# A change to a kernel

A Trainium2 kernel in raw Bass. Each change is traced through the code before it is run; then its result is given, and at the end why.

## The inputs

From the reference program:

~~~python
D_MODEL = 1024
BATCH = 1
SEQ = 512
DEPTH = 2
HEAD_DIM = 64
Q_BLOCK = 128
EPS = 1e-6
NEG_INF = -1e30
A_HEADS = 8
A_PATTERNS = ((128, 1), (512, 4), (2048, 16))
B_HEADS = 4
B_DK = 64
B_DV = 128
B_GATE_RANK = 16
B_GATE_TAU = 16.0
B_CHUNK = 64
C_HEADS = 8
C_KV_HEADS = 2
C_WINDOW = 128
D_HEADS = 8
D_Q_RANK = 384
D_KV_RANK = 256
D_NOPE = 64
D_ROPE = 32
D_V = 64
ROPE_BASE = 10000.0
D_FF = -(-8 * D_MODEL // (3 * 256)) * 256
L0_IN_SIZES = (A_HEADS * HEAD_DIM, A_HEADS * HEAD_DIM, A_HEADS * HEAD_DIM,
               B_HEADS * B_DK, B_HEADS * B_DK, B_HEADS * B_DV, B_HEADS * B_DV, B_GATE_RANK)
L0_IN = sum(L0_IN_SIZES)
L0_MIX = A_HEADS * HEAD_DIM + B_HEADS * B_DV
L1_IN_SIZES = (C_HEADS * HEAD_DIM, C_KV_HEADS * HEAD_DIM, C_KV_HEADS * HEAD_DIM,
               D_Q_RANK, D_KV_RANK, D_ROPE)
L1_IN = sum(L1_IN_SIZES)
L1_MIX = C_HEADS * HEAD_DIM + D_HEADS * D_V
N_EVEN = (DEPTH + 1) // 2
N_ODD = DEPTH // 2
GRID_W = 64
CTX_LEN = 256
N_MIXERS = 2
def setup_inputs(seed=0):
    out = dict(first_inputs(seed))
    for name, value in second_inputs(seed + 1).items():
        if name != "x":
            out[name + "_2"] = value
    return out
def setup_inputs(seed=0):
    import zlib
    import numpy as np
    out = dict(_drawn_inputs(seed))
    spreads = {}
    factors = {'norm_ffn_post': 3.097,
     'gla_norm': 3.304,
     'mla_q_norm': 8.0,
     'mla_kv_norm': 7.469,
     'ctx_2': 2.899,
     'c_ctx_2': 3.631,
     'norm1_g_2': 2.757,
     'norm2_g_2': 3.103,
     'ga_b_in_2': 8.0,
     'ga_ln_g_2': 8.0,
     'ga_ln_b_2': 8.0,
     'ga_b_s_2': 5.233,
     'ga_b_out_2': 8.0,
     'rw_w1_2': 8.0,
     'rw_w2_2': 8.0,
     'rw_a0_2': 3.274,
     'rw_a1_2': 6.447,
     'rw_a2_2': 6.36,
     'rw_k_k_2': 172.128,
     'rw_k_a_2': 2.945,
     'rw_ln_g_2': 6.78,
     'rw_ln_b_2': 62.059,
     'moe_b_grp_2': 8.0,
     'moe_b_exp_2': 8.0,
     'swa_sinks': 24.155}
    for name, (base, spread) in spreads.items():
        noise = np.random.default_rng([zlib.crc32(name.encode()), seed]).standard_normal(out[name].shape)
        drawn = base * np.exp(spread * noise) if base else spread * noise
        out[name] = jnp.asarray(drawn.astype(out[name].dtype))
    for name, factor in factors.items():
        out[name] = (out[name] * factor).astype(out[name].dtype)
    return out
~~~

## The kernel

This version passes the check below. Parts that the changes do not touch are left out, as marked.

~~~python
import math
from contextlib import ExitStack
import numpy as np
import concourse.bass as bass
from concourse import mybir
F32 = mybir.dt.float32
F32R = mybir.dt.float32r
I32 = mybir.dt.int32
ACT = mybir.ActivationFunctionType
ALU = mybir.AluOpType
AX = mybir.AxisListType
P = 128
D = 1024
# ... lines 14 to 21 left out
class Stage:
    zeroed = []
# ... lines 24 to 29 left out
    def sb(self, name, shape, dt=F32):
        return self.stack.enter_context(self.nc.sbuf_tensor(f"{self.name}_{name}", shape, dt))
    def ps(self, name, shape, dt=F32):
        return self.stack.enter_context(self.nc.psum_tensor(f"{self.name}_{name}", shape, dt))
    def sem(self, name):
        s = self.nc.alloc_semaphore(f"{self.name}_{name}")
        self.sems.append(s)
        return s
    def block(self):
        return self.nc.Block()
    def __exit__(self, *exc):
        self.stack.close()
        if exc[0] is None:
            for s in Stage.zeroed:
# ... lines 44 to 46 left out
            Stage.zeroed = self.sems
def twice(x):
    return x.rearrange("p (o n) -> p o n", o=1).broadcast_to([x.shape[0], 2, x.shape[1]])
class Chain:
    def __init__(self, eng, sem, base=0):
        self.eng, self.sem, self.base, self.n = eng, sem, base, 0
# ... lines 53 to 62 left out
def project(nc, name, hT, n_tok, jobs, const=None, parts=None, mix=None):
    with Stage(nc, name) as st:
# ... lines 65 to 76 left out
        stored, mixed = st.sem("stored"), st.sem("mixed")
# ... lines 78 to 99 left out
        with st.block() as block:
            @block.sync
            def _(sp):
                def store(c):
# ... lines 104 to 107 left out
                    for dst, src in jobs[c].get("stores", ()):
                        sp.dma_start(dst, src).then_inc(stored, 16)
# ... lines 110 to 129 left out
                if n_stores:
                    sp.wait_ge(stored, 16 * n_stores)
# ... lines 132 to 179 left out
def project_split(nc, name, hT, n_tok, jobs, const=None, parts=None, mix=None):
    RAW = 4
    with Stage(nc, name) as st:
# ... lines 183 to 192 left out
        stored, mixed = st.sem("stored"), st.sem("mixed")
# ... lines 194 to 216 left out
        with st.block() as block:
            @block.sync
            def _(sp):
                def store(c):
# ... lines 221 to 224 left out
                    for dst, src in jobs[c].get("stores", ()):
                        sp.dma_start(dst, src).then_inc(stored, 16)
# ... lines 227 to 234 left out
                if n_stores:
                    sp.wait_ge(stored, 16 * n_stores)
# ... lines 237 to 304 left out
def copy_to(dest, columns=None):
    def epi(which, engine, chain, j, n0, ps):
        ps = ps[:, 0:columns or ps.shape[1]]
        if which == "act":
            return engine.activation(dest(j, n0), ps, ACT.Copy)
        return engine.tensor_copy(dest(j, n0), ps)
    return epi
def norm_transpose(nc, name, S, tiles, hT, cols=None, rows=None, h_dram=None, scaled=True, lo=None):
    T = len(tiles)
# ... lines 314 to 316 left out
    with Stage(nc, name) as st:
# ... lines 318 to 327 left out
        stored = [st.sem("stored0"), st.sem("stored1")]
# ... lines 329 to 352 left out
        with st.block() as block:
# ... lines 354 to 365 left out
            def _(dve):
# ... lines 367 to 370 left out
                def make(t):
                    if t >= 2:
                        dve.wait_ge(turned, (t - 1) * halves)
                        if h_dram is not None:
                            dve.wait_ge(stored[t % 2], 16 * (t // 2))
# ... lines 376 to 411 left out
            if h_dram is not None:
                @block.sync
                def _(sp):
                    for t in range(T):
                        sp.wait_ge(xn_ready, t + 1)
                        sp.dma_start(h_dram[t * P:(t + 1) * P, :], xn[t % 2][:]).then_inc(stored[t % 2], 16)
                    for u in range(min(2, T)):
                        sp.wait_ge(stored[u], 16 * ((T - u + 1) // 2))
def residual_norm(nc, name, S, y, x_tiles, gain_row):
    T = len(x_tiles)
# ... lines 422 to 462 left out
def attention(nc, name, S, qT, kT, v, out, heads, dh, scale, back, group=1, slope0=None, rel=None, extra=None,
              causal=None, sinks=None):
    W = 4 * P
    with Stage(nc, name) as st:
# ... lines 467 to 474 left out
        logits = [st.sb(f"logits{b}", [P, W]) for b in range(2)]
# ... lines 476 to 490 left out
        stored = [st.sem(f"stored{u}") for u in range(2)]
# ... lines 492 to 497 left out
        with st.block() as block:
            @block.sync
            def _(sp):
# ... lines 501 to 505 left out
                def load(h, u):
                    hk = h // group if group > 1 else h
                    sp.dma_start(q[u][:], qT[bass.ds(h, 1), :, :].rearrange("a d t -> (a d) t")).then_inc(head_loaded[u], 16)
                    sp.dma_start(k[u][:], kT[bass.ds(hk, 1), :, :].rearrange("a d t -> (a d) t")).then_inc(head_loaded[u], 16)
                    sp.dma_start(vv[u][:], v.rearrange("(t p) c -> p t c", p=P)[:, :, bass.ds(hk * HD, HD)]).then_inc(head_loaded[u], 16)
                    if sinks is not None:
                        sp.dma_start(sink[u][:], sinks[bass.ds(h, 1)].partition_broadcast(P)).then_inc(head_loaded[u], 16)
                def store(h, u):
                    sp.wait_ge(out_scaled, h * NT + NT + AHEAD)
                    sp.dma_start(out.rearrange("(t p) c -> p t c", p=P)[:, :, bass.ds(h * HD, HD)], o[u][:]).then_inc(stored[u], 16)
                load(0, 0)
                load(1, 1)
                with sp.Fori(0, heads // 2 - 1) as i:
                    for u in range(2):
                        store(2 * i + u, u)
                        sp.wait_ge(stored[u], 16 * i + 16)
                        load(2 * i + 2 + u, u)
                for u in range(2):
                    store(heads - 2 + u, u)
                    sp.wait_ge(stored[u], 16 * (heads // 2))
            @block.tensor
            def _(pe):
                pe.sem_inc(scores_ready, AHEAD)
                pe.sem_inc(turned, AHEAD)
                pe.sem_inc(out_ready, AHEAD)
# ... lines 531 to 563 left out
            def _(act):
                act.sem_inc(probs_ready, AHEAD)
                with act.Fori(0, heads // 2) as i:
                    for u in range(2):
                        for b in range(NT):
# ... lines 569 to 574 left out
                            act.activation(probs[b % 2][:, 0:w], logits[b % 2][:, 0:w], ACT.Exp, bias=negtop[b % 2][:],
                                           accum_out=den[b % 2][:]).then_inc(probs_ready, 1)
            @block.vector
            def _(dve):
                dve.sem_inc(max_ready, AHEAD)
                dve.sem_inc(turned_copied, AHEAD)
                dve.sem_inc(out_scaled, AHEAD)
# ... lines 582 to 588 left out
                def biggest(n, u, b, steps):
# ... lines 590 to 592 left out
                    dve.sem_inc(unit_begun, 1)
                    steps.step(nc.vector.tensor_tensor_reduce(out=logits[b % 2][:, 0:w], in0=ps_s[b % 2][:, 0:w], in1=bias[u][:, W - w:W],
# ... lines 595 to 632 left out
def attention_tables():
# ... lines 634 to 638 left out
    return {
# ... lines 640 to 642 left out
        "zero_extra": np.zeros((P, 4 * P), f),
# ... lines 644 to 646 left out
def gla_decay(nc, name, S, z, log_a):
    width = z.shape[1] * z.shape[2]
    with Stage(nc, name) as st:
        t1, t2 = st.sb("t1", [P, width]), st.sb("t2", [P, width])
        act_step, dve_step, stored = st.sem("act_step"), st.sem("dve_step"), st.sem("stored")
        zf = z[:].rearrange("p t c -> p (t c)")
        with st.block() as block:
# ... lines 654 to 666 left out
            def _(sp):
                sp.wait_ge(dve_step, 2)
                sp.dma_start(log_a.rearrange("(t p) c -> p t c", p=P), t1[:].rearrange("p (t c) -> p t c", t=NT)).then_inc(stored, 16)
                sp.wait_ge(stored, 16)
def gla(nc, name, S, qT, kT, v, r, log_a, tri, norm_row, out, col0):
    NC = SEQ // B_CHUNK
    with Stage(nc, name) as st:
# ... lines 674 to 689 left out
        const_loaded, loaded, stored = st.sem("const_loaded"), [st.sem(f"loaded{u}") for u in range(2)], st.sem("stored")
# ... lines 691 to 696 left out
        with st.block() as block:
            @block.sync
            def _(sp):
                sp.dma_start(trit[:], tri).then_inc(const_loaded, 16)
                sp.dma_start(normt[:], norm_row.partition_broadcast(P)).then_inc(const_loaded, 16)
                def load(h, u):
                    for dst, src in ((qs, qT), (ks, kT)):
                        sp.dma_start(dst[u][:], src[bass.ds(h, 1), :, :].rearrange("a d t -> (a d) t")).then_inc(loaded[u], 16)
                    for dst, src, w in ((vts, v, B_DV), (rts, r, B_DV), (las, log_a, B_DK)):
                        sp.dma_start(dst[u][:], src.rearrange("(t p) c -> p t c", p=P)[:, :, bass.ds(h * w, w)]).then_inc(loaded[u], 16)
                load(0, 0)
                load(1, 1)
                sp.sem_inc(o_free, 1)
                def finish(h, u):
                    sp.wait_ge(dve_step, h * V + V)
                    sp.sem_inc(inputs_free, 1)
                    sp.dma_start(out.rearrange("(t p) c -> p t c", p=P)[:, :, bass.ds(h * B_DV + col0, B_DV)], o[:]).then_inc(stored, 16)
                def release(h):
                    sp.wait_ge(stored, 16 * h + 16)
                    sp.sem_inc(o_free, 1)
# ... lines 717 to 725 left out
            def _(pe):
                pe.wait_ge(const_loaded, 32)
                with pe.Fori(0, B_HEADS // 2) as i:
                    for u in range(2):
# ... lines 730 to 742 left out
                        pe.sem_inc(pe_passed, 1)
# ... lines 744 to 778 left out
            def _(dve):
                dve.wait_ge(const_loaded, 32)
                with dve.Fori(0, B_HEADS // 2) as i:
                    for u in range(2):
# ... lines 783 to 788 left out
                        steps.mark(nc.vector.tensor_tensor(chunks(mid), c3, c3[:, :, B_CHUNK // 2 - 1:B_CHUNK // 2].broadcast_to([B_DK, NC, B_CHUNK]), ALU.subtract))
                        steps.step(nc.vector.tensor_tensor(chunks(last), c3[:, :, B_CHUNK - 1:B_CHUNK].broadcast_to([B_DK, NC, B_CHUNK]), c3, ALU.subtract))
# ... lines 791 to 795 left out
                        steps.mark(nc.vector.tensor_tensor(att[:], p_att[:], trit[:].rearrange("s (a c) -> s a c", a=1).broadcast_to([P, NT, P]), ALU.mult))
# ... lines 797 to 818 left out
def swiglu_up(nc, name, h_hi, h_lo, w_gate_up, guT, cond, ada_w, ada, spare):
    AC = ada_w.shape[1] // (FT + 2)
    assert AC * (FT + 2) == ada_w.shape[1]
    with Stage(nc, name) as st:
# ... lines 823 to 835 left out
        with st.block() as block:
            @block.sync
            def _(sp):
                def load(s):
                    sp.dma_start(w[:], w_gate_up[bass.ds(s, 1)].rearrange("a p g k f -> (a p) g k f")).then_inc(loaded, 16)
                def load_ada(c, u):
                    sp.dma_start(ada_buf[u], ada_w[:, bass.ds(c * AC, AC)].rearrange("(k p) n -> p k n", p=P)).then_inc(ada_loaded[u], 16)
# ... lines 843 to 857 left out
            def _(pe):
                pe.sem_inc(up_ready, AHEAD)
# ... lines 860 to 897 left out
            def _(dve):
                dve.sem_inc(multiplied, AHEAD)
                def ada_terms(c, u, k0):
                    dve.wait_ge(ada_loaded[u], 16 * k0 + 16)
                    for n in range(TERMS):
                        k, which = n // 2, n % 2
                        dst, src = ada[:, which, bass.ds(c * AC, AC)], ada_buf[u][:, k, :]
# ... lines 905 to 911 left out
                    dve.sem_inc(ada_done, 1)
                for u in range(2):
                    ada_terms(u, u, 0)
                with dve.Fori(0, FT // 2) as i:
                    for u in range(2):
# ... lines 917 to 919 left out
                        nc.vector.tensor_tensor(guT[:, bass.ds(s, 1), :].rearrange("p a t -> p (a t)"), sg[u][:], p_u[u][:], ALU.mult).then_inc(multiplied, 1)
# ... lines 921 to 929 left out
def mla_heads(nc, name, S, q, kv, k_rope, cos, sin, qT_d, kT_d, v_d):
    half = D_ROPE // 2
    HQ = D_NOPE + D_ROPE
    with Stage(nc, name) as st:
# ... lines 934 to 942 left out
        stored, v_stored = [st.sem(f"stored{b}") for b in range(4)], st.sem("v_stored")
# ... lines 944 to 948 left out
        with st.block() as block:
            @block.sync
            def _(sp):
# ... lines 952 to 955 left out
                for g in range(G):
                    sp.wait_ge(emptied[g % 2], g // 2 + 1)
                    dst = qT_d if g < D_HEADS else kT_d
                    sp.dma_start(dst[g % D_HEADS], outT[g % 4][:]).then_inc(stored[g % 4], 16)
                for b in range(4):
                    sp.wait_ge(stored[b], 16 * (G // 4))
# ... lines 962 to 966 left out
            def empty(which, engine, eng, g):
                eng.wait_ge(turned, g + 1)
                if g >= 4:
                    eng.wait_ge(stored[g % 4], 16 * (g // 4))
# ... lines 971 to 975 left out
            def _(dve):
                steps = Chain(dve, dve_step)
                dve.wait_ge(loaded, 32)
                for t in range(NT):
                    x1, x2 = q4[:, t, :, D_NOPE:D_NOPE + half], q4[:, t, :, D_NOPE + half:HQ]
                    c = ct[:, t:t + 1, :].broadcast_to([P, D_HEADS, half])
                    s = sn[:, t:t + 1, :].broadcast_to([P, D_HEADS, half])
# ... lines 983 to 994 left out
                for t in range(NT):
                    steps.mark(nc.vector.tensor_copy(kk[:, t, :, D_NOPE:HQ], kp[:, t:t + 1, :].broadcast_to([P, D_HEADS, D_ROPE])))
# ... lines 997 to 1050 left out
def first_block(nc, S, a, x_tiles, hT, mods):
# ... lines 1052 to 1062 left out
    with ExitStack() as mem:
        def sb(n, shape):
            return mem.enter_context(nc.sbuf_tensor(n, shape, F32))
# ... lines 1066 to 1091 left out
    with ExitStack() as mem:
        def sb(n, shape):
            return mem.enter_context(nc.sbuf_tensor(n, shape, F32))
# ... lines 1095 to 1133 left out
def modulation(nc, name, S, ada, bias_cols, gcol, cols, mods):
    N = N_MOD * KD
    with Stage(nc, name) as st:
# ... lines 1137 to 1140 left out
        summed, biased, turned, copied, dve_step, stored = (st.sem(n) for n in ("summed", "biased", "turned", "copied", "dve_step", "stored"))
        with st.block() as block:
# ... lines 1143 to 1168 left out
            def _(sp):
                for w in range(2):
                    sp.wait_ge(copied, w + 1)
                    sp.dma_start(mods[w].rearrange("(k p) -> k p", p=P), rows[w][:]).then_inc(stored, 16)
                sp.wait_ge(stored, 32)
# ... lines 1174 to 1229 left out
                    steps.mark(nc.vector.bn_aggr(mv[:], stats[:].rearrange("p b s -> p (b s)")))
                    steps.wait()
                    nc.vector.tensor_scalar(variance[:], mv[:, 1:2], 1.0, None, ALU.mult).then_inc(var_ready, 1)
                    dve.wait_ge(rms_ready, t + 1)
                    steps.step(nc.vector.reciprocal(rstd[:], rms[:]))
                    steps.step(nc.vector.tensor_scalar(v[:, t, :], v[:, t, :], mv[:, 0:1], rstd[:, 0:1], ALU.subtract, ALU.mult))
                    steps.step(nc.vector.tensor_tensor(v[:, t, :], v[:, t, :], gain[:], ALU.mult))
                    nc.vector.tensor_tensor(v[:, t, :], v[:, t, :], shift[:], ALU.add).then_inc(normed, 1)
                    if t:
                        gate(t - 1)
                gate(NA - 1)
            @block.scalar
            def _(act):
                for t in range(NA):
                    act.wait_ge(var_ready, t + 1)
                    nc.scalar.activation(rms[:], variance[:], ACT.Sqrt, bias=S.eps[:, 1:2]).then_inc(rms_ready, 1)
            @block.tensor
            def _(pe):
                pe.wait_ge(loaded, 64)
                for t in range(NA):
                    pe.wait_ge(normed, t + 1)
                    for q in range(4):
                        n = 4 * t + q
                        if n >= 8:
                            pe.wait_ge(emptied, n - 7)
                        for g in range(4):
                            gg = 4 * q + g
                            nc.tensor.matmul(banks[n % 8][:, g, :], v[:, t, gg * P:(gg + 1) * P], ws[:, gg, :], start=True, stop=False)
                            mm = nc.tensor.matmul(banks[n % 8][:, g, :], S.ones[0:1, :], bs[0:1, gg, :], start=False, stop=True)
                        mm.then_inc(mixed, 1)
UNIT = 64
SPILL_PAIRS = (12, 8)
BASE_PAIRS = N_EXP // 2
RING = 6
def route(nc, name, S, logits, T, spill_pairs, a, dest, weight, table, experts):
    n_pairs = BASE_PAIRS + spill_pairs
    n_spill = 2 * spill_pairs
    M = 2 * T - 1
    with Stage(nc, name) as st:
        def sb(n, shape, dt=F32):
            return st.sb(n, shape, dt)
        rank4, rank8 = sb("rank4", [P, 4]), sb("rank8", [P, 8])
        before, column = sb("before", [P, P]), sb("column", [P, 1])
        tokens, zeros = sb("tokens", [P, T], I32), sb("zeros", [P, n_pairs], I32)
        gm, gsum, gtop = sb("gm", [P, T]), sb("gsum", [P, T]), sb("gtop", [P, T])
        gd, ge, gs, goh = (sb(n, [P, T, 4]) for n in ("gd", "ge", "gs", "goh"))
        part = sb("part", [P, T, 4, 8])
        el, el2, sc1 = sb("el", [P, T, 8]), sb("el2", [P, T, 8]), sb("sc1", [P, T, 8])
        oh = [sb(f"oh{n}", [P, T, 8]) for n in range(2)]
        top = [sb(f"top{n}", [P, T]) for n in range(2)]
        first = sb("first", [P, T])
        diff, ediff, den, share = sb("diff", [P, T]), sb("ediff", [P, T]), sb("den", [P, T]), sb("share", [P, T])
        E = [sb(f"E{n}", [P, T, 4, 8]) for n in range(2)]
        both = sb("both", [P, T, N_EXP])
        steps_of, base, spill = sb("steps", [P, M]), sb("base", [P, N_EXP]), sb("spill", [P, N_EXP])
        over = sb("over", [P, N_EXP, M])
        counts, blocks, ends, starts = sb("counts", [P, N_EXP]), sb("blocks", [P, N_EXP]), sb("ends", [P, N_EXP]), sb("starts", [P, N_EXP])
        place, late, picked = sb("place", [P, T, N_EXP]), sb("late", [P, T, N_EXP]), sb("picked", [P, T, N_EXP])
        destf = sb("destf", [P, 2, T])
        past, owner, owner_i = sb("past", [P, N_EXP]), sb("owner", [P, 1]), sb("owner_i", [P, 1], I32)
        evens, begun = sb("evens", [P, spill_pairs]), sb("begun", [P, spill_pairs])
        pairs, pairs_i = sb("pairs", [P, 1]), sb("pairs_i", [P, 1], I32)
        p_pos, p_cnt = st.ps("p_pos", [P, T, N_EXP]), st.ps("p_cnt", [P, N_EXP])
        loaded, dve_step, exp_ready, counted = st.sem("loaded"), st.sem("dve_step"), st.sem("exp_ready"), st.sem("counted")
        stored, cleared, table_cleared = st.sem("stored"), st.sem("cleared"), st.sem("table_cleared")
        rank_ready, shifted, differed, placed, owned = (st.sem(n) for n in ("both_ready", "shifted", "differed", "placed", "owned"))
        scattered = S.scattered
        def bc(x, n):
            return x.rearrange("p (t o) -> p t o", o=1).broadcast_to([P, T, n])
        def table_row(x, n):
            return x.rearrange("p (o n) -> p o n", o=1).broadcast_to([P, T, n])
        consts = ((rank4, a["rank8"][:, 4:8]), (rank8, a["rank8"]), (before, a["before"]), (column, a["column"]),
                  (tokens, a["token_ids"][:, 0:T]), (evens, a["evens"][:, 0:spill_pairs]),
                  (steps_of, a["unit_steps"][:, 0:M]), (base, a["unit_base"]), (spill, a["unit_spill"]))
        LOADED = 16 * len(consts)
        with st.block() as block:
            @block.sync
            def _(sp):
                for dst, src in consts:
                    sp.dma_start(dst[:], src).then_inc(loaded, 16)
                sp.wait_ge(cleared, 1)
                sp.dma_start(table.rearrange("(p b) o -> p (b o)", p=P), zeros[:]).then_inc(table_cleared, 16)
                sp.wait_ge(owned, 1)
                sp.dma_start(experts[0:n_spill].rearrange("(p o) -> p o", o=1), owner_i[0:n_spill, :]).then_inc(stored, 16)
                sp.dma_start(experts[n_spill:n_spill + 1].rearrange("(p o) -> p o", o=1), pairs_i[0:1, :]).then_inc(stored, 16)
                sp.wait_ge(stored, 32)
            @block.gpsimd
            def _(pool):
                nc.gpsimd.memset(zeros[:], 0).then_inc(cleared, 1)
                pool.wait_ge(placed, 1)
                pool.wait_ge(table_cleared, 16)
                pool.wait_ge(loaded, LOADED)
                for n in range(2):
                    for t in range(T):
                        pool.indirect_dma_start(table, bass.IndirectOffsetOnAxis(dest[:, n, t:t + 1], 0), tokens[:, t:t + 1], None).then_inc(scattered, 16)
                pool.wait_ge(scattered, 16 * 2 * T)
            @block.scalar
            def _(act):
                act.wait_ge(shifted, 1)
                nc.scalar.activation(ge[:], gd[:], ACT.Exp).then_inc(exp_ready, 1)
                act.wait_ge(differed, 1)
                nc.scalar.activation(ediff[:], diff[:], ACT.Exp).then_inc(exp_ready, 1)
            @block.tensor
            def _(pe):
                pe.wait_ge(loaded, LOADED)
                pe.wait_ge(rank_ready, 1)
                for t in range(T):
                    for t2 in range(t + 1):
                        nc.tensor.matmul(p_pos[:, t, :], before[:] if t2 == t else S.ones[:], both[:, t2, :], start=(t2 == 0), stop=(t2 == t))
                for t in range(T):
                    mm = nc.tensor.matmul(p_cnt[:], S.ones[:], both[:, t, :], start=(t == 0), stop=(t == T - 1))
                mm.then_inc(counted, 1)
            @block.vector
            def _(dve):
                c = Chain(dve, dve_step)
                V = nc.vector
                dve.wait_ge(loaded, LOADED)
                gl = logits[:, :, 0:4]
                c.step(V.tensor_reduce(gm[:], gl, AX.X, ALU.max))
                V.tensor_tensor(gd[:], gl, bc(gm[:], 4), ALU.subtract).then_inc(shifted, 1)
                dve.wait_ge(exp_ready, 1)
                c.mark(V.tensor_reduce(gsum[:], ge[:], AX.X, ALU.add))
                c.step(V.tensor_scalar(gs[:], gd[:], 0.0, None, ALU.is_ge))
                c.step(V.tensor_tensor(gs[:], gs[:], table_row(rank4[:], 4), ALU.mult))
                c.step(V.tensor_reduce(gtop[:], gs[:], AX.X, ALU.max))
                c.step(V.tensor_tensor(goh[:], gs[:], bc(gtop[:], 4), ALU.is_equal))
                goh8 = goh[:].rearrange("p t (g o) -> p t g o", o=1).broadcast_to([P, T, 4, 8])
                c.step(V.tensor_tensor(part[:], logits[:, :, 4:36].rearrange("p t (g e) -> p t g e", g=4), goh8, ALU.mult))
# ... lines 1358 to 1360 left out
                for n, src in enumerate((el, el2)):
# ... lines 1362 to 1368 left out
                    for t in range(T):
                        c.mark(V.tensor_tensor(E[n][:, t], goh[:, t, :].rearrange("p (g o) -> p g o", o=1).broadcast_to([P, 4, 8]),
                                               oh[n][:, t:t + 1, :].broadcast_to([P, 4, 8]), ALU.mult))
# ... lines 1372 to 1377 left out
                c.step(V.reciprocal(weight[:, 0, :], den[:]))
                c.mark(V.tensor_tensor(weight[:, 1, :], weight[:, 0, :], ediff[:], ALU.mult))
                dve.wait_ge(counted, 1)
                c.step(V.tensor_copy(counts[:], p_cnt[:]))
                c.step(V.tensor_tensor(over[:], counts[:].rearrange("p (e o) -> p e o", o=1).broadcast_to([P, N_EXP, M]),
                                       steps_of[:].rearrange("p (o m) -> p o m", o=1).broadcast_to([P, N_EXP, M]), ALU.is_gt))
# ... lines 1384 to 1393 left out
                V.tensor_copy(dest[:], destf[:]).then_inc(placed, 1)
# ... lines 1395 to 1402 left out
def slot_source(s, e, w_gu, w_d):
    if s < KD // 2:
        return w_gu[bass.ds(e, 1), :, 2 * s:2 * s + 2].rearrange("a p k g f -> (a p) k (g f)")
    d = s - KD // 2
    return w_d[bass.ds(e, 1), :, 2 * d:2 * d + 2].rearrange("a p k f -> (a p) k f")
def first_weights(nc, name, ring, slot_loaded, w_gu, w_d):
    with Stage(nc, name) as st:
        with st.block() as block:
            @block.sync
            def _(sp):
                for s in range(RING):
                    for half in range(2):
                        sp.dma_start(ring[:, s, half], slot_source(s, half, w_gu, w_d)).then_inc(slot_loaded[s], 16)
def experts_run(nc, name, S, spill_pairs, table, experts, h, w_gu, w_d, y, ring, slot_loaded):
    KH = HID // P
    GU = KD // 2
    halves = (slice(0, UNIT), slice(UNIT, P))
    n_spill = 2 * spill_pairs
    with Stage(nc, name) as st:
        erow = st.sb("experts", [1, n_spill + 1], I32)
        rows = st.sb("rows", [P, 1], I32)
        xg, xT = st.sb("xg", [P, D]), st.sb("xT", [P, KD, P])
        sg, act_in = st.sb("gate", [P, HID]), st.sb("gated", [P, HID])
        aT = st.sb("gatedT", [P, KH, P])
        yo = st.sb("y", [P, D])
        p_x = [st.ps(f"p_x{n}", [P, 4, P]) for n in range(2)]
        p_g, p_u, p_a = st.ps("p_g", [P, HID]), st.ps("p_u", [P, HID]), st.ps("p_a", [P, KH, P])
        p_y = [st.ps(f"p_y{n}", [P, BANK]) for n in range(2)]
        experts_loaded, rows_loaded = st.sem("experts_loaded"), st.sem("rows_loaded")
        gathered = S.gathered
        slot_used = st.sem("slot_used")
        x_turned, x_copied = st.sem("x_turned"), [st.sem("x_copied0"), st.sem("x_copied1")]
# ... lines 1435 to 1441 stand in the diff
        with st.block() as block:
            @block.sync
            def _(sp):
                sp.dma_start(erow[:], experts[0:n_spill + 1].rearrange("(o b) -> o b", o=1)).then_inc(experts_loaded, 16)
                def load_rows(i):
                    sp.dma_start(rows[:], table[bass.ds(i * P, P), :]).then_inc(rows_loaded, 16)
                def refill(i, pair):
                    for s in range(RING):
                        sp.wait_ge(slot_used, RING * (i - 1) + s + 1)
                        for half in range(2):
                            sp.dma_start(ring[:, s, half], slot_source(s, pair[half], w_gu, w_d)).then_inc(slot_loaded[s], 16)
                def store(i):
                    sp.wait_ge(y_copied[0], i + 2)
                    sp.wait_ge(y_copied[1], i + 2)
# ... lines 1456 to 1461 stand in the diff
                    refill(i + 1, (2 * i + 2, 2 * i + 3))
                    store(i)
                with sp.Fori(0, spill_pairs) as j:
                    with sp.If(j < spilled):
                        sp.wait_ge(gathered, 16 * j + 16 * BASE_PAIRS)
                        load_rows(j + BASE_PAIRS)
# ... lines 1468 to 1475 stand in the diff
                    pool.wait_ge(rows_loaded, 16 * i + 16)
# ... lines 1477 to 1482 stand in the diff
                with pool.Fori(0, spill_pairs) as j:
                    with pool.If(j < spilled):
                        gather(j + BASE_PAIRS)
                pool.wait_ge(gathered, 16 * spilled + 16 * BASE_PAIRS)
            @block.tensor
            def _(pe):
                spilled = spilled_pairs(pe)
                pe.sem_inc(x_turned, 1)
                def pair(i):
                    pe.wait_ge(gathered, 16 * i + 16)
                    for n in range(2):
                        for q in range(4):
                            d = 4 * n + q
                            mm = nc.tensor.transpose(p_x[n][:, q, :], xg[:, d * P:(d + 1) * P], S.ident[:, :])
                        mm.then_inc(x_turned, 1)
                    pe.wait_ge(x_copied[0], i + 1)
                    pe.wait_ge(x_copied[1], i + 1)
                    pe.wait_ge(gated, i + 1)
                    for s in range(GU):
                        pe.wait_ge(slot_loaded[s], 32 * i + 32)
                        for k in range(2):
                            kd = 2 * s + k
                            for g, p in enumerate((p_g, p_u)):
                                for half, r in enumerate(halves):
                                    mm = nc.tensor.matmul(p[r, :], xT[:, kd, r], ring[:, s, half, k, g * HID:(g + 1) * HID],
                                                          start=(kd == 0), stop=(kd == KD - 1), skip_group_check=True)
                        mm.then_inc(slot_used, 1)
                    pe.wait_ge(slot_used, RING * i + GU)
                    pe.sem_inc(products_ready, 1)
                    pe.wait_ge(gated, i + 2)
                    for k in range(KH):
                        mm = nc.tensor.transpose(p_a[:, k, :], act_in[:, k * P:(k + 1) * P], S.ident[:, :])
# ... lines 1515 to 1528 left out
                    pe.sem_inc(y_ready, 1)
                with pe.Fori(0, BASE_PAIRS) as i:
                    pair(i)
                with pe.Fori(0, spill_pairs) as j:
                    with pe.If(j < spilled):
                        pair(j + BASE_PAIRS)
            @block.scalar
            def _(act):
                spilled = spilled_pairs(act)
                act.sem_inc(y_copied[0], 1)
                def pair(i):
# ... lines 1540 to 1547 left out
                    act.wait_ge(stored, 16 * i)
                    nc.scalar.activation(yo[:, 0:BANK], p_y[0][:], ACT.Copy).then_inc(y_copied[0], 1)
                with act.Fori(0, BASE_PAIRS) as i:
                    pair(i)
                with act.Fori(0, spill_pairs) as j:
                    with act.If(j < spilled):
                        pair(j + BASE_PAIRS)
            @block.vector
            def _(dve):
                spilled = spilled_pairs(dve)
                dve.sem_inc(gated, 1)
                dve.sem_inc(y_copied[1], 1)
                def pair(i):
# ... lines 1561 to 1566 left out
                    dve.wait_ge(stored, 16 * i)
                    nc.vector.tensor_copy(yo[:, BANK:D], p_y[1][:]).then_inc(y_copied[1], 1)
                with dve.Fori(0, BASE_PAIRS) as i:
                    pair(i)
                with dve.Fori(0, spill_pairs) as j:
                    with dve.If(j < spilled):
                        pair(j + BASE_PAIRS)
def combine(nc, name, S, streams, dest, weight, y):
    tiles = [(x, w) for w, (xs, _) in enumerate(streams) for x in xs]
    T = len(tiles)
    with Stage(nc, name) as st:
# ... lines 1578 to 1581 left out
        with st.block() as block:
# ... lines 1583 to 1587 left out
            def _(pool):
                for t in range(T):
                    if t >= 2:
                        pool.wait_ge(dve_step, 4 * (t - 1))
                    for n in range(2):
                        pool.indirect_dma_start(ya[n][t % 2][:], None, y, bass.IndirectOffsetOnAxis(dest[:, n, t:t + 1], 0)).then_inc(fetched[t % 2], 16)
# ... lines 1594 to 1596 left out
            def _(dve):
                steps = Chain(dve, dve_step)
                dve.wait_ge(loaded, 16 * len(streams))
                for t, (x, w) in enumerate(tiles):
                    dve.wait_ge(fetched[t % 2], 32 * (t // 2 + 1))
                    y0, y1 = ya[0][t % 2][:], ya[1][t % 2][:]
                    steps.step(nc.vector.tensor_scalar(y0, y0, weight[:, 0, t:t + 1], None, ALU.mult))
                    steps.step(nc.vector.scalar_tensor_tensor(out=y0, in0=y1, scalar=weight[:, 1, t:t + 1], in1=y0, op0=ALU.mult, op1=ALU.add))
# ... lines 1605 to 1609 left out
            "before": (i[:, None] < i[None, :]).astype(np.float32),
            "column": i[:, None].astype(np.float32), "evens": np.tile(np.arange(0, 2 * max(SPILL_PAIRS), 2, dtype=np.float32), (P, 1)),
            "unit_steps": np.tile(np.arange(UNIT, 2 * NA * UNIT, UNIT, dtype=np.float32), (P, 1)),
            "unit_base": np.tile(np.arange(0, N_EXP * UNIT, UNIT, dtype=np.float32), (P, 1)),
            "unit_spill": np.tile(UNIT * (N_EXP - 1 - np.arange(N_EXP, dtype=np.float32)), (P, 1)),
            "token_ids": (np.arange(NA)[None, :] * P + i[:, None]).astype(np.int32)}
SECOND_COLS = (("norm1_g_2", 2 * KD), ("ga_b_in_2_u", W_GMLP // P))
def moe(nc, name, S, a, layer, streams, hT, mods):
    tiles = [(t, w) for ts, w in streams for t in ts]
    T = len(tiles)
    spill_pairs = SPILL_PAIRS[layer]
    rows_all = (BASE_PAIRS + spill_pairs) * P
    assert 2 * spill_pairs >= 2 * T * P // UNIT - 1
    h = dram(nc, name + "_h", [T * P, D])
    table, experts = dram(nc, name + "_table", [rows_all, 1], I32), dram(nc, name + "_experts", [P], I32)
    y = dram(nc, name + "_y", [rows_all, D])
    w_gu, w_d = a["moe_w_gu_2"][layer], a["moe_w_down_2"][layer]
    slot_loaded = S.ring_sems[layer]
    with ExitStack() as mem:
        def sb(n, shape, dt=F32):
            return mem.enter_context(nc.sbuf_tensor(f"{name}_{n}", shape, dt))
        dest, weight = sb("dest", [P, 2, T], I32), sb("weight", [P, 2, T])
        with ExitStack() as mem1:
            ring = mem1.enter_context(nc.sbuf_tensor(f"{name}_ring", [P, RING, 2, 2, D], F32))
            first_weights(nc, name + "w", ring, slot_loaded, w_gu, w_d)
            with ExitStack() as mem2:
                rows = [[mem2.enter_context(nc.sbuf_tensor(f"{name}_row{w}{n}", [P, D], F32)) for n in range(2)] for w in range(len(streams))]
                modulation_rows(nc, name + "m", mods, a["norm2_g_2"][layer], [(r[0][:], r[1][:]) for r in rows])
                norm_transpose(nc, name + "n", S, [t for t, _ in tiles], hT, rows=[(rows[w][0][:], rows[w][1][:]) for _, w in tiles], h_dram=h)
                logits = mem2.enter_context(nc.sbuf_tensor(f"{name}_logits", [P, T, 36], F32))
                brow = mem2.enter_context(nc.sbuf_tensor(f"{name}_brow", [1, P], F32))
                load_all(nc, name + "b", [(brow[:], a["moe_b_2"][layer].rearrange("(o c) -> o c", o=1))])
                project(nc, name + "g", hT, T * P, [dict(w=a["moe_w_route_2"][layer], mode="T", bias=brow[:], epi=copy_to(lambda j, n0: logits[:, j, :], 36))],
                        const={"ones": S.ones})
                S.scattered = S.pool_sems[layer][0]
                route(nc, name + "r", S, logits, T, spill_pairs, a, dest, weight, table, experts)
            S.gathered = S.pool_sems[layer][1]
            experts_run(nc, name + "e", S, spill_pairs, table, experts, h, w_gu, w_d, y, ring, slot_loaded)
        S.fetched = S.pool_sems[layer][3:5]
        combine(nc, name + "c", S, [(ts, mods[w, 5 * D:6 * D]) for ts, w in streams], dest, weight, y)
def gmlp(nc, S, a, x_tiles, c_tiles, hT, mods):
    with ExitStack() as mem:
        def sb(n, shape):
            return mem.enter_context(nc.sbuf_tensor("gm_" + n, shape, F32))
        uT = sb("uT", [P, GROUPS, ALL])
        bias_u = S.second_cols[:, 2 * KD:2 * KD + W_GMLP // P]
        with ExitStack() as mem2:
            v = mem2.enter_context(nc.sbuf_tensor("gm_v", [P, NA, W_GMLP], F32))
            brow = mem2.enter_context(nc.sbuf_tensor("gm_brow", [1, W_GMLP], F32))
            load_all(nc, "gmb", [(brow[:], a["ga_b_in_2_v"].rearrange("(o c) -> o c", o=1))])
            def epi_u(c):
                def epi(which, engine, chain, j, n0, ps):
                    f = 4 * c + j
                    return engine.activation(uT[:, f, n0:n0 + ps.shape[1]], ps, ACT.Gelu, bias=bias_u[:, f:f + 1])
                return epi
            def epi_v(c):
                def epi(which, engine, chain, j, n0, ps):
                    return engine.activation(v[:, j, c * BANK:(c + 1) * BANK], ps, ACT.Gelu)
                return epi
            w = a["ga_w_in_2"]
            jobs = [dict(w=w[:, c * BANK:(c + 1) * BANK], mode="F", eng="act", epi=epi_u(c)) for c in range(4)]
            jobs += [dict(w=w[:, W_GMLP + c * BANK:W_GMLP + (c + 1) * BANK], mode="T", eng="act", bias=brow[0:1, c * BANK:(c + 1) * BANK], epi=epi_v(c)) for c in range(4)]
            project_split(nc, "gmi", hT, ALL, jobs, const={"ones": S.ones})
            spatial_gate(nc, "gms", S, uT, v, (a["ga_ln_g_2"], a["ga_ln_b_2"]), a["ga_w_sT_2"], a["ga_b_s_2"])
        brow = sb("brow_out", [1, D])
        gates = [sb(f"gate{w}", [P, D]) for w in range(2)]
        W = BANK
        tmp = sb("tmp", [P, 2, W])
        load_all(nc, "gmc", [(brow[:], a["ga_b_out_2"].rearrange("(o c) -> o c", o=1))] +
                 [(gates[w][:], mods[w, 2 * D:3 * D].partition_broadcast(P)) for w in range(2)])
        tiles = x_tiles + c_tiles
# ... lines 1681 to 1691 left out
def second_layout(inp):
# ... lines 1693 to 1702 left out
    out["moe_w_route_2"] = np.ascontiguousarray(np.concatenate([g("moe_w_grp_2"), g("moe_w_exp_2"), np.zeros((2, D, P - 36), np.float32)], 2))
    out["moe_b_2"] = np.ascontiguousarray(np.concatenate([g("moe_b_grp_2"), g("moe_b_exp_2"), np.zeros((2, P - 36), np.float32)], 1))
# ... lines 1705 to 1752 left out
def rwkv_scan(nc, name, S, a, kF, rF, sgF, aF, vS, yS, bS):
# ... lines 1754 to 1762 left out
    with Stage(nc, name) as st:
        sb = st.sb
# ... lines 1765 to 1784 left out
        T = sb("T", [P, STEPS, P])
# ... lines 1786 to 1797 left out
        names = ("lw_ready sq_ready g_ready ss_ready nrm_ready exp_ready cleared bd_ready pb_ready pb_masked pn_ready pn_masked tr_ready tr_copied "
# ... lines 1799 to 1814 left out
        def over4(m):
            return m.rearrange("p (o t) -> p o t", o=1).broadcast_to([P, 4, P])
# ... lines 1817 to 1825 left out
        with st.block() as block:
            @block.sync
            def _(sp):
                for dst, src in ((masks, "rw_masks"), (join, "rw_join"), (join0, "rw_join0"), (keep, "rw_keep"), (halves, "rw_halves")):
                    sp.dma_start(dst[:], a[src]).then_inc(s["const_loaded"], 16)
                def load(h):
                    hs = bass.ds(h * HK, HK)
# ... lines 1833 to 1835 left out
                    sp.dma_start(cols[:], a["rw_cols"][bass.ds(h, 1)].rearrange("a p c -> (a p) c")).then_inc(s["loaded"], 16)
                def load_v(h, u):
                    for z, rows in ((0, lo), (1, hi)):
                        sp.dma_start(vs[u][rows, :, :], vS[z].rearrange("s t c -> t s c")[:, :, bass.ds(h * HK, HK)]).then_inc(v_loaded[u], 16)
                def store(d, src, h, sem):
                    for z, rows in ((0, lo), (1, hi)):
                        sp.dma_start(d[z].rearrange("(c t) n -> t c n", t=CH)[:, :, bass.ds(h * HK, HK)], src[rows, :, :]).then_inc(sem, 16)
# ... lines 1843 to 1845 left out
                def factors(h):
# ... lines 1847 to 1849 left out
                    sp.sem_inc(s["y_free"], 1)
                    sp.sem_inc(s["bonus_free"], 1)
                def body(h, u, k, walk, ahead):
# ... lines 1853 to 1863 left out
                    sp.sem_inc(s["bonus_free"], 1)
                    if walk:
                        sp.wait_ge(s["stored_y"], walk[0] * 32 + 32)
                        sp.sem_inc(s["y_free"], 1)
# ... lines 1868 to 1871 left out
            def _(pool):
                for x in (*at_ctx, *at_rt, bh, kh, rk):
                    nc.gpsimd.memset(x[:], 0.0).then_inc(s["cleared"], 1)
# ... lines 1875 to 1886 left out
                def factors(h):
                    pool.wait_ge(s["cleared"], 7)
# ... lines 1889 to 1965 left out
            def _(dve):
                dve.wait_ge(s["const_loaded"], 80)
                dve.wait_ge(s["cleared"], 7)
# ... lines 1969 to 1982 left out
                def factor_part(c, h, u, slot):
# ... lines 1984 to 1988 left out
                    if slot == 2:
                        c.step(V.scalar_tensor_tensor(out=cs(G), in0=cs(L)[:, :, CH - 1:CH].broadcast_to([P, STEPS, CH]), scalar=-0.5, in1=cs(L), op0=ALU.mult, op1=ALU.add))
# ... lines 1991 to 2022 left out
                def body(h, u, k, walk, ahead):
# ... lines 2024 to 2050 left out
                    V.tensor_tensor(yb[lo, :, :], vs[u][lo, CSTEPS:, :], bon[lo, :].rearrange("p (c o) -> p c o", o=1).broadcast_to([HK, lat, HK]), ALU.mult)
                    V.tensor_tensor(yb[hi, ::-1, :], vs[u][hi, CSTEPS:, :], bon[hi, :].rearrange("p (c o) -> p c o", o=1).broadcast_to([HK, lat, HK]), ALU.mult).then_inc(s["bonus_done"], 1)
# ... lines 2053 to 2196 left out
def rwkv_tables():
    i = np.arange(CH)
    z1 = np.zeros((CH, CH))
# ... lines 2200 to 2215 left out
def rwkv_join(nc, name, S, a, yS, bS, gate, out):
    with Stage(nc, name) as st:
# ... lines 2218 to 2227 left out
        def per_head(x):
            return x[:].rearrange("p (h o) -> p h o", o=1).broadcast_to([P, HEADS, HK])
# ... lines 2230 to 2382 left out
def final_norm(nc, S, x_tiles, gain, out):
    T = len(x_tiles)
    with Stage(nc, "fin") as st:
# ... lines 2386 to 2389 left out
        stored = st.sem("stored")
        with st.block() as block:
            @block.sync
            def _(sp):
                sp.dma_start(row[:], gain.partition_broadcast(P)).then_inc(row_loaded, 16)
                for t in range(T):
                    sp.wait_ge(scaled, t + 1)
                    sp.dma_start(out[t * P:(t + 1) * P, :], y[:, t, :]).then_inc(stored, 16)
                sp.wait_ge(stored, 16 * T)
# ... lines 2399 to 2424 left out
def network(nc, a, out):
    Stage.zeroed = []
    S = Shared()
    with ExitStack() as mem:
        def sb(n, shape):
            return mem.enter_context(nc.sbuf_tensor(n, shape, F32))
        S.ring_sems = [[nc.alloc_semaphore(f"slot_loaded{l}{n}") for n in range(RING)] for l in range(2)]
        S.pool_sems = [[nc.alloc_semaphore(f"pool_dma{l}{n}") for n in range(7)] for l in range(2)]
        S.ident, S.ones, S.eps = sb("identity", [P, P]), sb("ones", [P, P]), sb("epsilons", [P, 4])
        S.eps6 = S.eps[:, 0:1]
        S.first_cols, S.second_cols, S.rw_cols = sb("first_columns", [P, 37]), sb("second_columns", [P, 32]), sb("rwkv_columns", [P, 88])
        mod_cols = sb("mod_columns", [P, 2, 4, KD])
        S.mod_cols = [[(mod_cols[:, l, 0], mod_cols[:, l, 1]), (mod_cols[:, l, 2], mod_cols[:, l, 3])] for l in range(2)]
        S.ada_cols, S.cond = sb("ada_columns", [P, 2, N_MOD * KD]), sb("condition", [P, KD, 2])
        S.rw_norm1 = S.rw_cols[:, 10 * KD:11 * KD]
# ... lines 2440 to 2442 left out
        def take_hT():
            taken.append(1)
            return hT_mem.enter_context(nc.sbuf_tensor(f"hT{len(taken)}", [P, KD, ALL], F32))
        S.take_hT, S.free_hT = take_hT, hT_mem.close
# ... lines 2447 to 2481 left out
~~~

## The check

Each version is built for the chip and then run in the instruction-level simulator with its race detector on. The run must end, and the outputs must be finite and agree with the reference within bounds. A version can fail by a data race, a semaphore race, a deadlock, NaN or inf, wrong values, a read of memory that it has not written, or a refusal by the build. The simulator fills memory that was never written with NaN and refuses most reads of bytes that still belong to an earlier tile.

## Change 1, to the kernel above

~~~diff
--- before.py
+++ after.py
@@ -1435,7 +1435,8 @@
         products_ready, silu_ready, gated = st.sem("products_ready"), st.sem("silu_ready"), st.sem("gated")
         a_turned, a_copied, y_ready = st.sem("a_turned"), st.sem("a_copied"), st.sem("y_ready")
         y_copied = [st.sem("y_copied0"), st.sem("y_copied1")]
-        stored, gather_free = st.sem("stored"), st.sem("gather_free")
+        stored, zeroed, gather_free = st.sem("stored"), st.sem("zeroed"), st.sem("gather_free")
+        zeros = st.sb("zeros", [P, D])
         def spilled_pairs(eng):
             eng.wait_ge(experts_loaded, 16)
             return eng.value_load(erow[0:1, n_spill:n_spill + 1], min_val=0, max_val=spill_pairs)
@@ -1456,6 +1457,7 @@
                     sp.dma_start(y[bass.ds(i * P, P), :], yo[:]).then_inc(stored, 16)
                 load_rows(0)
                 spilled = spilled_pairs(sp)
+                sp.wait_ge(zeroed, 1)
                 with sp.Fori(0, BASE_PAIRS - 1) as i:
                     sp.wait_ge(gathered, 16 * i + 16)
                     load_rows(i + 1)
@@ -1468,8 +1470,10 @@
                         pair = [sp.value_load(erow[0:1, bass.ds(2 * j + half, 1)], min_val=0, max_val=N_EXP - 1) for half in range(2)]
                         refill(j + BASE_PAIRS, pair)
                         store(j + BASE_PAIRS - 1)
+                    with sp.Else():
+                        sp.dma_start(y[bass.ds((j + BASE_PAIRS) * P, P), :], zeros[:]).then_inc(stored, 16)
                 store(spilled + BASE_PAIRS - 1)
-                sp.wait_ge(stored, 16 * spilled + 16 * BASE_PAIRS)
+                sp.wait_ge(stored, 16 * (BASE_PAIRS + spill_pairs))
             @block.gpsimd
             def _(pool):
                 def gather(i):
@@ -1477,6 +1481,7 @@
                     pool.wait_ge(x_turned, 2 * i + 1)
                     pool.sem_inc(gather_free, 1)
                     pool.indirect_dma_start(xg[:], None, h, bass.IndirectOffsetOnAxis(rows[:, 0:1], 0)).then_inc(gathered, 16)
+                nc.gpsimd.memset(zeros[:], 0.0).then_inc(zeroed, 1)
                 spilled = spilled_pairs(pool)
                 with pool.Fori(0, BASE_PAIRS) as i:
                     gather(i)
~~~

### Trace

1. The diff, in order.
- Hunk 1: new semaphore `zeroed` and new SBUF tensor `zeros`, [P, D] F32, 4096 bytes per partition.
- Hunk 2: SP waits `zeroed` >= 1 before its base loop.
- Hunk 3: an `Else` in SP's spill loop stores `zeros` to rows (j + BASE_PAIRS)*P of `y` with +16 on `stored`. The last wait becomes 16*(BASE_PAIRS + spill_pairs).
- Hunk 4: Pool memsets `zeros` with +1 on `zeroed`, ahead of its value load.

2. Is `zeros` written before it is read? Pool runs `nc.gpsimd.memset(zeros[:], 0.0).then_inc(zeroed, 1)`, and the increment rides on the engine instruction itself. SP passes `sp.wait_ge(zeroed, 1)` before any loop, so every zero store follows the memset. Pool reaches the memset without any wait on SP inside this block, so no cycle forms. F32 in SBUF is a legal memset target, and both DMA sides are F32. This part is covered by the `zeroed` wait.

3. Bounds and overlap in `y`. The ring loops cover `N_EXP // 2` = 16 base pairs (`E` has 4 x 8 experts). `rows_all` is (16 + spill_pairs)*128. With spill_pairs = 12 the last zero row block is j = 11, rows 3456 to 3583, and the tensor has 3584 rows. Real stores cover pairs 0 to 15 + spilled, zero stores cover 16 + spilled to 27. These are disjoint, so no DRAM write overlap arises.

4. Does the final count close? Real stores number 16 + spilled and zero stores number spill_pairs - spilled. The sum is 28 for layer 0, thus 448, the same as 16*(16 + 12). For layer 1 it is 24 stores, 384. The closing wait counts everything exactly, so there is no hang there.

5. Is the `Else` taken at all? Layer 0 has at most 768 tokens (SEQ + CTX_LEN), with two distinct experts each. Each expert holds at most 768 = 12 units, hence 11 spill units beyond its base unit, 22 for two experts, or 11 pairs. That is under 12. With 512 tokens the bound is 7 + 7 units, 7 pairs, under 8. The lines computing the count are left out, but by this need at least one zero store is issued.

6. Who else waits on `stored`? Scalar has `act.wait_ge(stored, 16 * i)` before it writes `yo[:, 0:BANK]`. Vector has `dve.wait_ge(stored, 16 * i)` before `yo[:, BANK:D]`. Their meaning is that stores 0 to i-1 have finished reading `yo`.

7. Trips before the change. `store(0)` waits `y_copied` >= 2, which follows the stored >= 0 waits. Pair 1 waits 16 and only store 0 can supply it. Store 1 is issued only after those copies, hence after store 0 is complete. A middle pair 7 waits 112 with seven stores issued. At most one increment source is in flight.

8. Trips after the change, with spilled = 0 as the simple case. The base loop's last trip, i = 14, ends with `store(14)`. SP does not wait for it. Next j = 0 takes the `Else`, and zero stores for rows 16 to 27 go out at once, each +16 on `stored`. Pair 15 on Scalar and Vector waits `stored` >= 240, meant for stores 0 to 14. With 224 present after store 13, the missing 16 can come from store 14 or from any of twelve zero stores.

9. Does issue order on SP save this? The Trainium skill on DMA says completion is not FIFO per issuing engine, and that with two DMAs in flight sharing one semaphore an intermediate wait can pass before the earlier one has landed. So the 240 wait can be met by mixed increments while store 14 still reads `yo`. The copies into `yo` would then overwrite bytes under that DMA.

10. Does spilled > 0 avoid it? With spilled = 3, trip j = 2 issues store(18), and j = 3 issues a zero store directly. Pair 19... the index needs correcting.

11. Correction: trip j = 2 issues store(17), the last pair is 18, and its wait is 288 for stores 0 to 17. Zero stores for 19 and up are in flight beside store 17. The same ambiguity holds for the last pair at any count below spill_pairs.

12. Remaining places. The 4096 extra bytes sit beside a ring of 98304 bytes; the full total cannot be formed from the printed lines. Nothing printed shows whether the builder's raw `Else` form differs from what is written.

13. Forecast: the first fault is the `stored` wait of the last pair, which increments of unrelated zero stores can meet, certain by structure. The overwrite of `yo` is its consequence. A semaphore race is expected to be reported ahead of the data race.

Verdict before the run: it fails with a semaphore race (chance of passing: 6 in 100).

### Result

The version failed with a semaphore race.

~~~text
SemaphoreRace: Activation (I-16136) waits for semaphore $177 moe0e_stored >= 288, which can be met by SP (I-15753) (incremented it to 288) and also by SP (I-15763) (incremented it to 432): on hardware the wait may pass after either.
~~~

## Trying a fix

Step 11 found it, with spilled = 3: 288 on moe0e_stored is pair 18's wait, properly met by store 17 (I-15753). I-15763 reaches 432 = 288 + 9 * 16, the ninth zero store. Zero stores must be ordered after the real stores' completion.

~~~diff
--- before.py
+++ after.py
@@ -1471,7 +1471,11 @@
                         refill(j + BASE_PAIRS, pair)
                         store(j + BASE_PAIRS - 1)
+                store(spilled + BASE_PAIRS - 1)
+                sp.wait_ge(stored, 16 * spilled + 16 * BASE_PAIRS)
+                with sp.Fori(0, spill_pairs) as j:
+                    with sp.If(j < spilled):
+                        sp.wait_ge(zeroed, 1)
                     with sp.Else():
                         sp.dma_start(y[bass.ds((j + BASE_PAIRS) * P, P), :], zeros[:]).then_inc(stored, 16)
-                store(spilled + BASE_PAIRS - 1)
                 sp.wait_ge(stored, 16 * (BASE_PAIRS + spill_pairs))
             @block.gpsimd
~~~

SP now waits for all 16 + spilled real stores before any zero store, so zero increments follow every increment that the Scalar and Vector waits count. The closing total stays 448 or 384, and the unused rows are still zeroed. The repeated `zeroed` wait only fills the If branch and is already met. The remaining risk is the unprinted builder's handling of a second conditional loop, or a hidden space limit; both weigh little. Chance of passing: 88 in 100.

The patched version passed the check.

The pass confirms that ordering the zero stores behind the real ones ends the report; no chip ran the patched version. It cures the fault with more order than needed: zero stores no longer overlap the last pair's work or its store. The try's "must be ordered after the real stores' completion" is too strict: even on `stored`, it is enough that they follow the completion of the stores that the last pair's waits count, or those waits themselves. A semaphore of their own would keep that overlap. The second `sp.wait_ge(zeroed, 1)` only fills a branch. No other printed place needs mending.

## Why change 1 failed

The deciding rule, in the Trainium skill's page on DMA, is that completion is not FIFO per issuing engine, so DMAs in flight on one semaphore can satisfy a wait meant for an earlier one. Before the change, each `store(i)` waited for `y_copied` >= i + 2, and those copies follow the `stored` wait. The zero stores have no such wait. On a chip, pair 18's copies could overwrite `yo` while store 17 reads it (not run).

The trace in hindsight. The forecast was right. Steps 8 and 9 decided it, and step 11 gave the exact wait.

Step 5 is false: "11 pairs. That is under 12" and "7 pairs, under 8" bound two experts only. With 64 rows to a unit and one base unit per expert, layer 0 counts of 705, 705 and 126 sum to 1536 and give 11 + 11 + 1 = 23 spill units, filling 12 pairs. Layer 1 counts of 449, 449 and 126 sum to 1024 and give 7 + 7 + 1 = 15 units, 8 pairs. This rests on the lines left out of `route` forming units that way. So the `Else` is not guaranteed by need; the run shows that it was taken.

Step 10's "trip j = 2 issues store(18)" is false, as step 11 says: 2 + 16 − 1 = 17. Its spilled = 3 was an example that the result bears out.

The patched version also keeps the copies off `yo` while a store reads it, because increments of the real stores alone can now meet their waits.

To carry over. When a change adds increments to a semaphore that is already waited on, check for each wait that does not count them that they are ordered after the wait or after the increments that it counts, even if the final total adds up.
